# A change to a kernel

A Trainium2 kernel in raw Bass. Each change is traced through the code before it is run; then its result is given, and at the end why.

## The inputs

From the reference program:

~~~python
D_MODEL = 2048
BATCH = 1
SEQ = 128
DEPTH = 2
DEC_BATCH = 1
DEC_SEQ = 128
PAST_LEN = 128
GRID_W = 64
HEAD_DIM = 64
BLK = 128
A_HEADS = 8
A_KV_HEADS = 2
A_GROUP = A_HEADS // A_KV_HEADS
WIN = 128
DIFF_HEADS = 4
DIFF_V_DIM = 2 * HEAD_DIM
NA_HEADS = 8
NA_ROWS = 8
NA_COLS = 16
F_GROUPS = 4
F_GROUP_W = 128
N_BRANCH = 4
BR_W = A_HEADS * HEAD_DIM
IN_W = A_HEADS * HEAD_DIM + 2 * A_KV_HEADS * HEAD_DIM + 2 * DIFF_HEADS * 2 * HEAD_DIM + DIFF_HEADS * DIFF_V_DIM + 3 * NA_HEADS * HEAD_DIM + F_GROUPS * F_GROUP_W
N_GROUPS = 4
EXP_PER_GROUP = 4
N_EXPERTS = N_GROUPS * EXP_PER_GROUP
TOP_K = 2
D_EXPERT = 256
ROPE_BASE = 10000.0
EPS = 1e-6
NEG = -1e30
kernel_name = 'hybrid_diffusion_prefix_trunk_step'
F32 = jnp.float32
_drawn_inputs = setup_inputs
def setup_inputs(seed: int = 0) -> dict:
    key = jax.random.key(seed)
    ks = iter(jax.random.split(key, 40))
    def nrm(shape, scale=1.0):
        return jax.random.normal(next(ks), shape, F32) * scale
    D = D_MODEL
    return {
        'x_prompt': nrm((BATCH, SEQ, D)),
        'x_sample': nrm((DEC_BATCH, DEC_SEQ, D)),
        'cache_attn_k': nrm((DEC_BATCH, DEPTH, PAST_LEN, A_KV_HEADS, HEAD_DIM)),
        'cache_attn_v': nrm((DEC_BATCH, DEPTH, PAST_LEN, A_KV_HEADS, HEAD_DIM)),
        'cache_diff_k': nrm((DEC_BATCH, DEPTH, PAST_LEN, DIFF_HEADS, 2, HEAD_DIM)),
        'cache_diff_v': nrm((DEC_BATCH, DEPTH, PAST_LEN, DIFF_HEADS, DIFF_V_DIM)),
        'cache_na_k': nrm((DEC_BATCH, DEPTH, PAST_LEN, NA_HEADS, HEAD_DIM)),
        'cache_na_v': nrm((DEC_BATCH, DEPTH, PAST_LEN, NA_HEADS, HEAD_DIM)),
        'c': nrm((DEC_BATCH, D)),
        'c_ctx': nrm((D,)),
        'w_mod': nrm((DEPTH, D, 6 * D), D ** -0.5),
        'b_mod': nrm((DEPTH, 6 * D), 0.01),
        'norm1_g': 1.0 + nrm((DEPTH, D), 0.05),
        'w_in': nrm((DEPTH, D, IN_W), D ** -0.5),
        'attn_sink': nrm((DEPTH, A_HEADS)),
        'diff_lambda': nrm((DEPTH, 4, HEAD_DIM), 0.1),
        'diff_sub_g': 1.0 + nrm((DEPTH, DIFF_V_DIM), 0.05),
        'na_rpb': nrm((DEPTH, NA_HEADS, 2 * NA_ROWS - 1, 2 * NA_COLS - 1), 0.1),
        'w_branch': nrm((DEPTH, N_BRANCH, BR_W, D), BR_W ** -0.5),
        'w_gate': nrm((DEPTH, D, N_BRANCH * D), D ** -0.5),
        'b_gate': nrm((DEPTH, N_BRANCH * D), 0.01),
        'w_out': nrm((DEPTH, D, D), D ** -0.5),
        'norm2_g': 1.0 + nrm((DEPTH, D), 0.05),
        'w_router_group': nrm((DEPTH, D, N_GROUPS), D ** -0.5),
        'b_router_group': nrm((DEPTH, N_GROUPS), 0.01),
        'w_router_expert': nrm((DEPTH, D, N_EXPERTS), D ** -0.5),
        'b_router_expert': nrm((DEPTH, N_EXPERTS), 0.01),
        'w_exp_gate': nrm((DEPTH, N_EXPERTS, D, D_EXPERT), D ** -0.5),
        'w_exp_up': nrm((DEPTH, N_EXPERTS, D, D_EXPERT), D ** -0.5),
        'w_exp_down': nrm((DEPTH, N_EXPERTS, D_EXPERT, D), D_EXPERT ** -0.5),
        'final_g': 1.0 + nrm((D,), 0.05),
    }
def setup_inputs(seed=0):
    import zlib
    import numpy as np
    out = dict(_drawn_inputs(seed))
    spreads = {}
    factors = {'b_gate': 3.48,
     'b_router_group': 3.093,
     'attn_sink': 8.0,
     'na_rpb': 2.879,
     'b_router_expert': 3.01}
    for name, (base, spread) in spreads.items():
        noise = np.random.default_rng([zlib.crc32(name.encode()), seed]).standard_normal(out[name].shape)
        drawn = base * np.exp(spread * noise) if base else spread * noise
        out[name] = __import__('jax').numpy.asarray(drawn.astype(out[name].dtype))
    for name, factor in factors.items():
        out[name] = (out[name] * factor).astype(out[name].dtype)
    return out
~~~

## The kernel

This version passes the check below. Parts that the changes do not touch are left out, as marked.

~~~python
import math
from contextlib import ExitStack
import numpy as np
import concourse.bass as bass
from concourse import mybir
F32 = mybir.dt.float32
F32R = mybir.dt.float32r
U32 = mybir.dt.uint32
I32 = mybir.dt.int32
ALU = mybir.AluOpType
ACT = mybir.ActivationFunctionType
AX = mybir.AxisListType
P = 128
TILES = 2
PROMPT, SAMPLE = 0, 1
COLS = 512
KB = 4
RAW_SLOTS = 4
SPLIT_SLOTS = 2
# ... lines 20 to 23 left out
EPS = 1e-6
# ... lines 25 to 32 left out
        self.at = {}
        self.loop = None
        self.first = False
    def next(self, name):
        k = self.at.get(name, 0)
        self.at[name] = k + 1
        if self.loop is None:
            return k
        register, first, start, rates = self.loop
        return (register - first) * rates.get(name, 0) + k
    def done(self, name):
        k = self.next(name)
        self.at[name] -= 1
        return k
# ... lines 47 to 97 left out
    places, at = {}, 0
# ... lines 99 to 102 left out
def trunk(nc, io, places, sizes):
    D = io["x_prompt"].shape[2]
    DEPTH = io["attn_sink"].shape[0]
    NK = D // P
    NE, DE, IN_W = sizes
    NCH = D // COLS
    MODS = 6 * D // COLS
    UPC = NK // KB
    FIRST = 2 * D // COLS
    def mod_stage(l, stage):
        spans = {"fourier": [(l, MODS - 4, MODS - 3)], "attention": [(l, MODS - 3, MODS)]}
        if l + 1 < DEPTH:
            spans = {"fourier": [(l, MODS - 4, MODS - 2)], "attention": [(l, MODS - 2, MODS), (l + 1, 0, 4)],
                     "norm": [(l + 1, 4, FIRST)]}
# ... lines 117 to 120 left out
    STORES = 1 + 2 * NCH
    STAGES = ("fourier", "attention", "norm", "turn back")
    MOD_ORDER = [(0, c) for c in range(FIRST)] + [m for l in range(DEPTH) for s in STAGES for m in mod_stage(l, s)]
# ... lines 124 to 129 left out
    DOWN = GROUP_N * NCH
    LAYER_CHUNKS = IN_CHUNKS + 1 + (2 * 4 + NCH) * NCH + NE + DOWN
    ROWS = 2 * KB
    EARLY = range(3, 3 + SPLIT_SLOTS * HALVES)
    W_OUT_SLOTS = {"unit": NCH} | {f"{n}{i}": NCH // RAW_SLOTS for n in ("in", "split") for i in range(RAW_SLOTS)}
    LAM = [0.8 - 0.6 * math.exp(-0.3 * l) for l in range(DEPTH)]
    with ExitStack() as ctx:
        spot = [(nc.sbuf_base + 31) // 32 * 32]
        def place(name, shape, dtype=F32, at=None):
            size = 4 * int(np.prod(shape[1:]))
            where = spot[0] if at is None else at
            t = nc.alloc_sbuf_tensor_at(name, shape, dtype, offset=where)
            if at is None:
                spot[0] += (size + 31) // 32 * 32
            return t
# ... lines 145 to 148 left out
        x = place("x", [P, TILES, D])
# ... lines 150 to 155 left out
        region = spot[0]
# ... lines 157 to 160 left out
        final_gain = place("final_gain", [P, D], at=mix)
        in_mod_w = place("in_mod_w", [P, 2, KB, COLS], at=region)
        in_mod_acc = place("in_mod_acc", [P, DENSE, 2, COLS], at=region + 16384)
        gate_mod_w = [place(f"gate_mod_w{i}", [P, KB, COLS], at=a) for i, a in enumerate((region + 32768, mix + 8192))]
        gate_mod_acc = place("gate_mod_acc", [P, 2, 2, COLS], at=mix)
        spot[0] += 4 * TILES * D
        hid_high = place("hid_high", [P, NE * 2, TILES, P], F32R, at=region)
        hid_low = place("hid_low", [P, NE * 2, TILES, P], F32R, at=region + 4 * NE * 2 * TILES * P)
        gate_row = place("gate_row", [P, TILES, D], at=mix)
        mixer_row = place("mixer_row", [P, TILES, D], at=region + 40960)
# ... lines 171 to 176 stand in the diff
        e_buf = place("e_buf", [P, 2, 1024])
        ones_at = spot[0] - 8192
        sig = place("sig", [P, TILES, COLS], at=spot[0] - 8192)
        prod = place("prod", [P, TILES, COLS], at=spot[0] - 4096)
# ... lines 181 to 194 left out
        gains = place("gains", [P, 2 * DEPTH, NK])
        scale_t = place("scale_t", [P, NK, TILES])
        cond = place("cond", [P, NK, 32])
        sub_g = place("sub_g", [P, DEPTH])
        sinks = place("sinks", [P, DEPTH, A_H])
        small = place("small", [P, 128])
        spans = place("spans", [P, 2, NE], I32, at=spot[0] - 256)
        numbers = place("numbers", [P, 3 * P], at=region)
        sort = place("sort", [P, TILES, 2 * P], at=region + 2048)
        ranks = place("ranks", [P, 256], at=region + 4096)
        diag = place("diag", [P, 2, COLS], at=full_at)
        sort_windows = place("sort_windows", [P, TILES, GROUP_N, P], at=region + 12288)
        by_token = place("by_token", [P, TILES, D], at=region + 16384)
        unsort_rest = place("unsort_rest", [P, TILES, P], F32R, at=region + 4 * NE * 4 * TILES * P)
# ... lines 209 to 211 left out
        router_b = place("router_b", [P, DEPTH, 20])
        route = place("route", [P, TILES, 96], at=region + 32768 + 240 * NK)
        ones = place("ones", [P, P], at=region + 66560)
        picked = place("picked", [P, TILES, 8])
# ... lines 216 to 221 stand in the diff
        esum = small[:, 32:40]
        rsum = small[:, 40:48]
        esink = small[:, 48:56]
        unit_cond = small[:, 96:104].rearrange("p (k w) -> p k w", w=2)
        sub_sq, sub_rstd = small[:, 56:60], small[:, 60:64]
# ... lines 227 to 241 left out
        chunk_read, gate_ready = sem("chunk_read"), sem("gate_ready")
# ... lines 243 to 250 left out
        squares, mean_ready, root_ready, normed_ready = sem("squares"), sem("mean_ready"), sem("root_ready"), sem("normed_ready")
# ... lines 252 to 260 left out
        sub_squares, sub_mean, sub_root, sub_ready, sub_turned = sem("sub_squares"), sem("sub_mean"), sem("sub_root"), sem("sub_ready"), sem("sub_turned")
# ... lines 262 to 273 left out
        out_sorted_high, out_back, added = sem("out_sorted_high"), sem("out_back"), sem("added")
# ... lines 275 to 303 left out
        def _(sp):
# ... lines 305 to 324 left out
            sp.dma_start(normed[0:NK, 0, 0:P], io["c_ctx"].rearrange("(k p) -> k p", p=P)).then_inc(start_in, 16)
            sp.dma_start(normed[NK:2 * NK, 0, 0:P], io["c"].rearrange("a (k p) -> (a k) p", p=P)).then_inc(start_in, 16)
            for l in range(DEPTH):
                sp.dma_start(normed[0:MODS * 4, 0, (1 + l) * P:(2 + l) * P],
                             io["b_mod"][l].rearrange("(k p) -> k p", p=P)).then_inc(start_in, 16)
            for l in range(DEPTH):
                for i, n in enumerate(("norm1_g", "norm2_g")):
                    r = (2 * l + i) * NK
                    sp.dma_start(normed[r:r + NK, 0, 3 * P:4 * P],
# ... lines 334 to 340 left out
            for l in range(DEPTH):
# ... lines 342 to 345 left out
            for l in range(DEPTH):
                def operands():
                    if l:
                        sp.wait_ge(added, NCH * l)
# ... lines 350 to 377 left out
                def mixers():
                    beside = mod_stage(l, "fourier") + mod_stage(l, "attention")
                    load_mods(beside[:1])
                    sp.wait_ge(chunk_read, LAYER_CHUNKS * l + IN_CHUNKS + 1)
# ... lines 382 to 395 left out
                def gates(n):
                    for b in range(4):
                        for j in range(UPC):
                            load(unit("w_gate", (n + (l * 4 + b) * NCH) * UPC + j))
# ... lines 400 to 416 left out
                        load(unit("w_branch", n + (l * 4 + b) * NCH))
                        if b == 1 and not at.first:
                            w_out(n - 1)
                def gate_mod(n, e):
                    load_dense([z[:, :, :] for z in gate_mod_w], l * MODS + GATE_MODS + NCH * (e // UPC) + n, e % UPC)
                def w_out(quarter):
                    for m in range(NCH):
                        load(unit("w_out", (m + l * NCH) * UPC + quarter))
                at.rounds(sp, NCH, gates, W_OUT_SLOTS)
                w_out(NCH - 1)
# ... lines 427 to 431 left out
                def routing():
                    sp.dma_start(numbers[:, :], io["numbers"]).then_inc(numbers_in, 16)
                    load_mods(mod_stage(l, "norm") + mod_stage(l, "turn back"))
# ... lines 435 to 444 left out
                def down(n):
                    for j in range(NE * DE // P // KB):
                        load(unit("w_exp_down", (n + l * NCH) * (NE * DE // P // KB) + j))
                at.rounds(sp, NCH, down)
            sp.wait_ge(added, NCH * DEPTH)
            sp.dma_start(final_gain[:, :], io["final_g"].rearrange("(a n) -> a n", a=1).broadcast_to([P, D])).then_inc(final_in, 16)
# ... lines 451 to 454 left out
            sp.wait_ge(cache_stored, 16 * 6 * DEPTH)
        @block.scalar
        def _(act):
            at = Cursor()
            def split_high(width=COLS):
                slot, part = at.parity("unit", RAW_SLOTS), at.parity("unit", SPLIT_SLOTS)
# ... lines 461 to 463 left out
                for h in range(HALVES):
                    need(act, unit_used, (u - SPLIT_SLOTS) * HALVES + h + 1)
                    ks = slice(h * HALF, (h + 1) * HALF)
                    act.activation(high_w[:, part, ks, 0:width], raw_w[:, slot, ks, 0:width], ACT.Copy).then_inc(high_ready, 1)
            def split_early(half):
                if half == 0:
                    act.wait_ge(raw_in[at.parity("unit", RAW_SLOTS)], at.done(f"in{at.parity('unit', RAW_SLOTS)}") * 16 + 16)
                slot, part, u = at.parity("unit", RAW_SLOTS), at.parity("unit", SPLIT_SLOTS), at.done("unit")
                act.wait_ge(unit_used, (u - SPLIT_SLOTS) * HALVES + half + 1)
                ks = slice(half * HALF, (half + 1) * HALF)
                act.activation(high_w[:, part, ks, :], raw_w[:, slot, ks, :], ACT.Copy).then_inc(high_ready, 1)
                if half == HALVES - 1:
                    at.next("unit")
                    at.next(f"in{slot}")
# ... lines 478 to 489 stand in the diff
                    act.wait_ge(norm_full, at.next("norm_group") + 1)
                    act.activation(in_high[:, g * KB:(g + 1) * KB, t, :],
                                   full[:, i % 2, :].rearrange("p (k n) -> p k n", n=P), ACT.Copy).then_inc(norm_high, 1)
# ... lines 493 to 505 stand in the diff
                    act.wait_ge(unit_used, (at.done("unit") - after) * HALVES)
                    for t in range(TILES):
                        dst, src = proj[:, t, bass.ds(col, width)], banks[copy_proj.pair * 2 + t][:, 0:width]
# ... lines 509 to 514 left out
                        copied.then_inc(chunk_read, 1)
                at.at["chunk"] = at.at.get("chunk", 0) - 1
                mods_done()
                def w_in_pair(i):
                    for h in range(2):
# ... lines 520 to 524 left out
                        else:
                            at.next("chunk")
# ... lines 527 to 541 left out
                for t in (SAMPLE, PROMPT):
                    n = at.next("fourier")
                    act.wait_ge(f_first, n + 1)
                    for g in range(2):
                        for part, scale in ((0, 1.0 / P), (1, -1.0 / P)):
                            src = banks[g][:, :].rearrange("p (g c n) -> p g c n", g=2, c=2)[:, :, part, :]
                            dst = e_buf[:, t, g * 512:(g + 1) * 512].rearrange("p (g c n) -> p g c n", g=2, c=2)[:, :, part, :]
# ... lines 549 to 564 left out
                def exps(G):
# ... lines 566 to 572 left out
                    for r in range(4):
                        bank, c = score_row(G, r, t)
                        k = 4 * (G % 2) + r
                        done = act.activation(e_buf[:, G % 2, r * w:(r + 1) * w], bank[:, c:c + w], ACT.Exp,
                                              bias=neg_top[:, k:k + 1], accum_out=esum[:, k:k + 1])
# ... lines 578 to 592 left out
                for G, (j, b, t, g) in enumerate(GROUPS):
# ... lines 594 to 600 left out
                    elif g == 1:
                        n = at.next("sub")
                        act.wait_ge(pv_done, NG * l + G + 1)
                        for h in range(B_H):
# ... lines 605 to 612 stand in the diff
                        copy_qk(j + 2)
                def gate_pair(b):
                    return (l * LAYER_CHUNKS + IN_CHUNKS + 1 + 2 * b) % 2
                def sigmoids(b, after, done_s, width=COLS):
                    act.wait_ge(unit_used, (at.done("unit") - after) * HALVES)
                    need(act, chunk_read, at.done("chunk") - 1)
# ... lines 619 to 623 left out
                def gates(n):
                    for b in range(4):
# ... lines 626 to 634 left out
                        at.next("chunk")
                        split_high()
                        sigmoids(gate_pair(b), 1, chunk_read)
                        at.next("chunk")
# ... lines 639 to 651 left out
                def w_out_splits():
                    for m in range(NCH):
                        split_high()
                        at.next("chunk")
                at.rounds(act, NCH, gates, W_OUT_SLOTS | {"chunk": NCH, "merged": TILES})
                split_high()
                split_high()
                merged_copies()
                split_high()
# ... lines 661 to 668 stand in the diff
                    act.activation(by_token[:, i % 2, i // 2 * COLS:(i // 2 + 1) * COLS], banks[i % 2][:, :], ACT.Copy).then_inc(back_copied, 1)
                for i in range(2):
                    copy_back(i)
                act.wait_ge(route_top, 2 * l + 1)
                for t in range(TILES):
                    done = act.activation(route[:, t, 64:68], route[:, t, 0:4], ACT.Exp, bias=route[:, t, 41:42],
                                          accum_out=route[:, t, 42:43])
# ... lines 676 to 680 left out
                mods_done.units += UPC * len(mod_stage(l, "norm") + mod_stage(l, "turn back"))
# ... lines 682 to 698 left out
                def gate_values(pair, after):
                    act.wait_ge(unit_used, (at.done("unit") - after) * HALVES)
                    need(act, chunk_read, at.done("chunk") - 1)
# ... lines 702 to 708 left out
                def window_piece(j, first):
                    at.next("window")
                    if first is not None:
                        act.wait_ge(unit_used, (at.done("unit") - UPC + 1) * HALVES)
                        ks = slice(j * KB, (j + 1) * KB)
                        act.activation(win_high[:, ks, :], by_slot[:, ks, bass.ds(first, P)], ACT.Copy).then_inc(window_high, 1)
                def experts(g):
                    first = None if at.first else act.value_load(spans[0:1, 0, bass.ds(g * PER, 1)], min_val=0, max_val=P)
                    for h in range(PER):
# ... lines 718 to 737 left out
                        at.next("chunk")
# ... lines 739 to 756 left out
                def down_pair(i):
                    for h in range(2):
                        for g in range(GROUP_N):
# ... lines 760 to 763 left out
                            else:
                                at.next("sorted_out")
                            at.next("chunk")
# ... lines 767 to 774 stand in the diff
            def split_low(width=COLS, beside=None):
                slot, part = at.parity("unit", RAW_SLOTS), at.parity("unit", SPLIT_SLOTS)
                u = at.next("unit")
                for h in range(HALVES):
                    dve.wait_ge(high_ready, u * HALVES + h + 1)
                    ks = slice(h * HALF, (h + 1) * HALF)
                    dve.tensor_tensor(low_w[:, part, ks, 0:width], raw_w[:, slot, ks, 0:width],
                                      high_w[:, part, ks, 0:width].bitcast(F32), ALU.subtract).then_inc(low_ready[slot], 1)
# ... lines 783 to 792 left out
            def dense_product(acc, weights, row, fresh):
                if fresh:
                    return dve.tensor_scalar(acc, weights, row, None, ALU.mult)
                return dve.scalar_tensor_tensor(acc, weights, row, acc, ALU.mult, ALU.add)
            def dense_store(layer, c, chunks, sums):
                dve.wait_ge(dense_summed, at.next("dense_store") + 1)
                own = mod[:, layer, bass.ds(4 * c, 4 * chunks), :]
                dve.tensor_tensor(own, own, sums.rearrange("p (k w) -> p k w", w=2), ALU.add).then_inc(dense_stored, 1)
            def split_early(half):
                slot, part, u = at.parity("unit", RAW_SLOTS), at.parity("unit", SPLIT_SLOTS), at.done("unit")
                dve.wait_ge(high_ready, u * HALVES + half + 1)
                ks = slice(half * HALF, (half + 1) * HALF)
                dve.tensor_tensor(low_w[:, part, ks, :], raw_w[:, slot, ks, :], high_w[:, part, ks, :].bitcast(F32),
# ... lines 806 to 813 left out
            def mod_store(layer, c):
# ... lines 815 to 817 left out
                dve.tensor_tensor(own, own, mod_bank[:, 0:8].rearrange("p (k w) -> p k w", w=2), ALU.add).then_inc(mod_stored, 1)
            def mod_step(units):
                for unit in range(max(units, 1)):
                    if at.done("mod_store") < at.done("mod_copy"):
                        mod_store(*MOD_ORDER[at.done("mod_store")])
                    if units:
                        at.at["mod_unit"] = at.done("mod_unit") + 1
                    if at.done("mod_unit") // UPC > at.done("mod_copy"):
# ... lines 826 to 835 stand in the diff
                if l or which:
                    root_mean_square()
                dve.drain()
                dve.scalar_tensor_tensor(scale_t[:, :, :], mod[:, l, scale:scale + NK, :], 1.0,
                                         gains[:, gain, :].unsqueeze(2).broadcast_to([P, NK, 2]), ALU.add, ALU.mult)
                def low(i):
                    t, g = i // KB, i % KB
                    dve.wait_ge(norm_high, at.next("norm_low") + 1)
                    dst = slice(g * KB, (g + 1) * KB)
                    dve.tensor_tensor(in_low[:, dst, t, :], full[:, i % 2, :].rearrange("p (k n) -> p k n", n=P),
                                      in_high[:, dst, t, :].bitcast(F32), ALU.subtract).then_inc(norm_low, 1)
                def scaled(t):
                    dve.tensor_scalar(normed[:, t, :], x[:, t, :], rstd[:, t:t + 1], None, ALU.mult).then_inc(normed_ready, 1)
                scaled(0)
                for i in range(2 * KB):
# ... lines 851 to 854 left out
                    for k in range(KB):
                        kk = g * KB + k
                        dst = by_token_t[:, kk, t, :] if which else full[:, i % 2, k * P:(k + 1) * P]
                        done = dve.tensor_scalar(dst, turn_banks[i % 2][:, k * P:(k + 1) * P],
                                                 scale_t[:, kk, t:t + 1], mod[:, l, shift + kk, t:t + 1], ALU.mult, ALU.add)
# ... lines 860 to 871 left out
            dve.tensor_copy(mod[:, :, :, :].rearrange("p l k w -> p (l k) w"),
                            mod_bank[:, 32:32 + DEPTH * MODS * 4].unsqueeze(2).broadcast_to([P, DEPTH * MODS * 4, 2]))
            dve.tensor_copy(gains[:, :, :].rearrange("p l k -> p (l k)"), mod_bank[:, 224:224 + 4 * NK])
            dve.tensor_tensor(cond[:, :, 0:2].rearrange("p k w -> p w k"),
                              mod_bank[:, 0:2 * NK].rearrange("p (w k) -> p w k", w=2),
                              sig[:, 0, 0:2 * NK].rearrange("p (w k) -> p w k", w=2), ALU.mult).then_inc(cond_ready, 1)
            root_mean_square()
# ... lines 879 to 883 left out
            dve.wait_ge(vectors_in, 16 * 4 * DEPTH)
            for l in range(DEPTH):
                dve.tensor_scalar(sub_g[:, l:l + 1], sub_g[:, l:l + 1], 1.0 - LAM[l], None, ALU.mult)
            for l in range(DEPTH):
                norm(l, 0)
                def w_in_pair(i):
# ... lines 890 to 902 left out
                    at.next("chunk")
                    at.next("chunk")
# ... lines 905 to 907 left out
                at.next("chunk")
                dve.wait_ge(chunk_read, LAYER_CHUNKS * l + IN_CHUNKS + 1)
                cos, sin = (constant("rope")[:, i * 32:(i + 1) * 32].rearrange("p (x f) -> p x f", x=2) for i in range(2))
                for a, n in ((AQ, 10), (BQ, 16)):
# ... lines 912 to 916 left out
                    dve.tensor_tensor(u, one, s, ALU.mult)
                    dve.tensor_tensor(v, two, s, ALU.mult)
                    dve.drain()
                    dve.tensor_tensor(one, one, c, ALU.mult)
                    dve.tensor_tensor(two, two, c, ALU.mult)
                    dve.drain()
                    dve.tensor_tensor(one, one, v, ALU.subtract)
                    dve.tensor_tensor(two, two, u, ALU.add).then_inc(roped, 1)
# ... lines 925 to 927 left out
                dve.tensor_tensor(quad[:, :, 0, :], quad[:, :, 0, :], quad[:, :, 1, :], ALU.mult)
                dve.drain()
                dve.tensor_reduce(lam_sum, quad[:, :, 0, :], AX.X, ALU.add).then_inc(lam_sum_ready, 1)
                dve.wait_ge(hankel_in, 64 * (l + 1))
                dve.tensor_tensor(hankel[:, :, :], hankel[:, :, :], mask.unsqueeze(1).broadcast_to([P, C_H, P]), ALU.add).then_inc(hankel_ready, 1)
                def out_rest(first, step, t, source, scale=None):
                    n = at.next("out")
                    dve.wait_ge(out_high, n + 1)
                    s = slice(first, first + step * (source.shape[1] - 1) + 1, step)
                    if scale is None:
                        done = dve.tensor_tensor(br_low[:, s, t, :], source, br_high[:, s, t, :].bitcast(F32), ALU.subtract)
                    else:
                        done = dve.scalar_tensor_tensor(br_low[:, s, t, :], source, scale, br_high[:, s, t, :].bitcast(F32),
                                                        ALU.mult, ALU.subtract)
# ... lines 942 to 950 left out
                dve.tensor_scalar(lam, lam, LAM[l], None, ALU.add)
                def tops(G):
# ... lines 953 to 965 left out
                    dve.tensor_scalar(neg_top[:, k:k + 4], top[:, k:k + 4], -1.0, None, ALU.mult).then_inc(top_ready, 1)
                def weights(G):
# ... lines 968 to 970 left out
                    if b == "A":
                        dve.tensor_tensor(esum[:, k:k + 4], esum[:, k:k + 4], esink[:, k:k + 4], ALU.add)
                        dve.drain()
                    dve.reciprocal(rsum[:, k:k + 4], esum[:, k:k + 4])
                    dve.drain()
                    e = e_buf[:, G % 2, 0:4 * w].rearrange("p (r n) -> p r n", n=w)
                    if b == "B":
                        odd = rsum[:, k + 1:k + 4:2]
                        dve.tensor_scalar(odd, odd, lam, None, ALU.mult)
                        dve.drain()
                        for h in range(2):
                            dve.tensor_scalar(e[:, 2 * h + 1, :], e[:, 2 * h + 1, :], rsum[:, k + 2 * h + 1:k + 2 * h + 2], None, ALU.mult)
                        dve.drain()
                        for h in range(2):
                            done = dve.scalar_tensor_tensor(e[:, 2 * h, :], e[:, 2 * h, :], rsum[:, k + 2 * h:k + 2 * h + 1],
                                                            e[:, 2 * h + 1, :], ALU.mult, ALU.subtract)
                    else:
                        done = dve.tensor_tensor(e, e, rsum[:, k:k + 4].unsqueeze(2).broadcast_to([P, 4, w]), ALU.mult)
# ... lines 989 to 992 left out
                for G, (j, b, t, g) in enumerate(GROUPS):
# ... lines 994 to 997 left out
                        weights(G + 1)
                    if b != "B":
                        first, step = (g, 2) if b == "A" else (8 + 2 * g, 1)
                        out_rest(first, step, t, banks[4][:, 0:2 * P].rearrange("p (k n) -> p k n", n=P))
# ... lines 1002 to 1010 stand in the diff
                                          sub_rstd.unsqueeze(2).broadcast_to([P, B_H, P]), ALU.mult).then_inc(sub_ready, 1)
                        out_rest(4, 1, t, banks[4][:, :].rearrange("p (k n) -> p k n", n=P), scale=sub_g[:, l:l + 1])
                    mod_step(0)
                def merge(pair, b, n, after):
                    at.next("chunk")
                    dve.drain()
                    dve.wait_ge(chunk_read, at.next("chunk"))
# ... lines 1018 to 1020 left out
                    cols = bass.ds(n * COLS, COLS)
                    for t in range(TILES):
                        dst = merged[:, t, :] if b == 0 else prod[:, t, :]
                        done = dve.tensor_tensor(dst, banks[2 * pair + t][:, :], sig[:, t, :], ALU.mult)
                    if b:
                        dve.drain()
                        done = dve.tensor_tensor(merged[:, :, :], merged[:, :, :], prod[:, :, :], ALU.add)
                    done.then_inc(chunk_read, 1)
# ... lines 1029 to 1031 left out
                def add_to_x(m, after):
                    at.next("chunk")
# ... lines 1034 to 1036 left out
                    cols = slice(m * COLS, (m + 1) * COLS)
                    for t in range(TILES):
                        dve.tensor_tensor(prod[:, t, :], banks[2 * pair + t][:, :], mixer_row[:, t, cols], ALU.mult)
                    dve.drain()
                    dve.tensor_tensor(x[:, :, cols], x[:, :, cols], prod[:, :, :], ALU.add).then_inc(chunk_read, 1)
# ... lines 1042 to 1060 left out
                def gate_mod_store(c, n):
                    dense_store(l, GATE_MODS + NCH * c + n, 1, mod_bank[:, 8 * c:8 * c + 8])
                def gates(n):
                    r = at.next("bg")
                    for b in range(4):
                        later = b or not at.first
                        for j in range(UPC):
# ... lines 1068 to 1075 left out
                            if b == 2 and j < 2 and not at.first:
                                add_to_x(NCH - 2 + j, 2)
# ... lines 1078 to 1094 left out
                at.at["chunk"] = LAYER_CHUNKS * l + IN_CHUNKS + 1
                at.rounds(dve, NCH, gates, {n: k for n, k in W_OUT_SLOTS.items() if n == "unit"} | {"chunk": NCH + 2, "merged": TILES, "dense_store": 1})
                split_low()
                split_low()
                merge(proj_pair(3), 3, NCH - 1, 2)
# ... lines 1100 to 1106 left out
                gate_mod_store(1, NCH - 1)
# ... lines 1108 to 1110 left out
                norm(l, 1, len(mod_stage(l, "norm")) * UPC // (2 * KB))
                dve.wait_ge(routed, l + 1)
                logits = banks[4][:, 0:64].rearrange("p (t n) -> p t n", t=2)
                for a, n, c in ((0, 4, 0), (8, 16, 4)):
                    dve.tensor_tensor(route[:, :, a:a + n], logits[:, :, c:c + n],
                                      router_b[:, l, c:c + n].unsqueeze(1).broadcast_to([P, 2, n]), ALU.add)
                dve.drain()
                def best(cols):
                    for t in range(TILES):
                        dve.max(picked[:, t, :], route[:, t, cols])
                    dve.drain()
                    for t in range(TILES):
                        dve.max_index(picked_at[:, t, :], picked[:, t, :], route[:, t, cols])
                    dve.drain()
                best(slice(0, 8))
                dve.tensor_copy(route[:, :, 40:41], picked_at[:, :, 0:1])
                dve.tensor_scalar(route[:, :, 41:42], picked[:, :, 0:1], -1.0, None, ALU.mult).then_inc(route_top, 1)
# ... lines 1128 to 1137 left out
                dve.tensor_scalar(route[:, :, 48:64], route[:, :, 24:40], 1e30, -1e30, ALU.mult, ALU.add)
                dve.tensor_tensor(route[:, :, 24:40], route[:, :, 24:40], route[:, :, 8:24], ALU.mult)
                dve.drain()
                dve.tensor_tensor(route[:, :, 24:40], route[:, :, 24:40], route[:, :, 48:64], ALU.add)
                dve.drain()
                best(slice(24, 40))
# ... lines 1144 to 1155 left out
                dve.tensor_tensor(place_in, before, ends[:, 0:4].unsqueeze(1).broadcast_to([P, TILES, GROUP_N]), ALU.add)
# ... lines 1157 to 1187 left out
                dve.tensor_tensor(comb[:, :, :], comb[:, :, :], route[:, :, 48:64], ALU.add).then_inc(comb_ready, 1)
# ... lines 1189 to 1205 left out
                def hidden(pair, e):
# ... lines 1207 to 1212 left out
                    done.then_inc(chunk_read, 1)
                def hid_rest(e, bank):
                    dve.wait_ge(hid_high_ready, at.next("hid") + 1)
                    cols = bass.ds(e * 512, 512)
# ... lines 1217 to 1255 left out
                def sorted_rest(pair):
# ... lines 1257 to 1261 left out
                    done.then_inc(chunk_read, 1)
                def add_back(n, out):
                    dve.drain()
                    dve.wait_ge(out_back, at.next("add_back") * GROUP_N + GROUP_N)
                    cols = bass.ds(n * COLS, COLS)
# ... lines 1267 to 1269 left out
                    dve.tensor_tensor(x[:, :, cols], x[:, :, cols], prod[:, :, :], ALU.add).then_inc(added, 1)
# ... lines 1271 to 1292 left out
            for t in range(TILES):
                dve.scalar_tensor_tensor(x[:, t, :], x[:, t, :], rstd[:, t:t + 1], final_gain[:, :], ALU.mult, ALU.mult).then_inc(final_scaled, 1)
        @block.tensor
        def _(pe):
            at = Cursor()
            def chunk(highs, lows, first_block, blocks, width=COLS, bias=None):
                pair = at.parity("chunk", 2)
                need(pe, chunk_read, at.next("chunk") - 1)
                for j in range(blocks // KB):
                    part, slot = at.parity("unit", SPLIT_SLOTS), at.parity("unit", RAW_SLOTS)
# ... lines 1303 to 1357 left out
            def norm(mods=0, routes=False):
                for i in range(2 * KB):
                    t, g = i // KB, i % KB
                    n = at.next("norm_group")
                    if g == 0:
                        pe.wait_ge(normed_ready, at.next("norm") + 1)
# ... lines 1364 to 1375 left out
            pe.wait_ge(start_in, 16 * (3 + DEPTH + 2 * DEPTH))
# ... lines 1377 to 1379 left out
            turn(mod_bank, 224, normed[0:4 * NK, 0, 3 * P:4 * P], 4 * NK).then_inc(start_turned, 1)
# ... lines 1381 to 1386 left out
            for l in range(DEPTH):
# ... lines 1388 to 1396 left out
                pe.wait_ge(chunk_read, LAYER_CHUNKS * l + IN_CHUNKS + 1)
# ... lines 1398 to 1531 left out
                def gates(n):
                    for b in range(4):
# ... lines 1534 to 1537 left out
                        if b == 0 and not at.first:
                            pe.wait_ge(chunk_read, at.done("chunk") - 1)
# ... lines 1540 to 1551 left out
                pe.wait_ge(chunk_read, at.done("chunk"))
# ... lines 1553 to 1625 left out
                def hid_turn(bank, half):
                    n = at.next("hid")
                    pe.wait_ge(chunk_read, at.done("chunk") - half)
# ... lines 1629 to 1633 left out
                def expert_chunk(turned_bank, piece, row, windows):
                    pair = at.parity("chunk", 2)
                    need(pe, chunk_read, at.next("chunk") - 1)
                    for j in range(UPC):
# ... lines 1638 to 1645 left out
                        part, slot = at.parity("unit", SPLIT_SLOTS), at.parity("unit", RAW_SLOTS)
                        at.next("unit")
                        u = at.next(f"split{slot}")
                        for k in range(KB):
# ... lines 1650 to 1652 left out
                            high, low = high_w[:, part, k, :], low_w[:, part, k, :]
# ... lines 1654 to 1680 left out
                def down_units(pair, g, windows):
                    for unit in (2 * g, 2 * g + 1):
                        part, slot = at.parity("unit", SPLIT_SLOTS), at.parity("unit", RAW_SLOTS)
                        at.next("unit")
                        u = at.next(f"split{slot}")
                        for k in range(KB):
# ... lines 1687 to 1690 left out
                            for z in windows:
                                out = banks[2 * pair + z][:, :]
                                pe.matmul(out, hid_high[:, kk, z, :], high_w[:, part, k, :], start=first, stop=False)
                                pe.matmul(out, hid_high[:, kk, z, :], low_w[:, part, k, :], start=False, stop=False)
                                done = pe.matmul(out, hid_low[:, kk, z, :], high_w[:, part, k, :], start=False, stop=last)
# ... lines 1696 to 1706 left out
                def back(out, g, sorted_chunks):
                    pe.wait_ge(chunk_read, sorted_chunks)
                    if g == 0:
                        need(pe, added, at.next("back") - 1)
                    of_windows(counts[g], lambda windows: back_products(out, g, windows))
                def down_pair(i):
                    for h in range(2):
                        for g in range(GROUP_N):
                            pair = at.parity("chunk", 2)
                            need(pe, chunk_read, at.next("chunk") - 1)
                            of_windows(counts[g], lambda windows: down_units(pair, g, windows))
                            if g or h or not at.first:
                                back(back_banks[h if g else (h + 1) % 2], (g - 1) % GROUP_N, at.done("chunk") - 1)
                at.rounds(pe, NCH // 2, down_pair)
# ... lines 1721 to 1727 stand in the diff
                for i in range(ROWS):
                    t, g = i // KB, i % KB
                    need(pool, row_summed, 2 * ROWS * l + i - 1 if i > 1 else 0)
                    for k in range(KB):
# ... lines 1732 to 1737 stand in the diff
                    t, g = i // KB, i % KB
                    need(pool, row_summed, 2 * KB * (2 * l + 1) + i - 1 if i > 1 else 0)
                    for k in range(KB):
# ... lines 1741 to 1746 stand in the diff
    const, places, pick, numbers = shape_constants()
    nc = bacc.Bacc("TRN2", target_bir_lowering=False, num_devices=1, dynamic_dma_scratch_size=64)
    arrays = {n: np.ascontiguousarray(a) for n, a in inputs.items()}
    rpb = arrays["na_rpb"]
# ... lines 1751 to 1753 left out
    def units(name, w):
        k, n = w.shape[-2:]
        cols = min(COLS, n)
        w = w.reshape(-1, k // (KB * P), KB, P, n // cols, cols)
        arrays[name] = np.ascontiguousarray(w.transpose(0, 4, 1, 3, 2, 5)).reshape(-1, P, KB * cols)
# ... lines 1759 to 1777 left out
    io = {n: nc.dram_tensor("in_" + n, a.shape, F32, kind="ExternalInput").ap() for n, a in arrays.items()}
    io |= {n: nc.dram_tensor("out_" + n, s, F32, kind="ExternalOutput").ap() for n, s in outs.items()}
# ... lines 1780 to 1782 left out
~~~

## The check

Each version is built for the chip and then run in the instruction-level simulator with its race detector on. The run must end, and the outputs must be finite and agree with the reference within bounds. A version can fail by a data race, a semaphore race, a deadlock, NaN or inf, wrong values, a read of memory that it has not written, or a refusal by the build. The simulator fills memory that was never written with NaN and refuses most reads of bytes that still belong to an earlier tile.

## Change 1, to the kernel above

~~~diff
--- before.py
+++ after.py
@@ -171,6 +171,7 @@
         merged_t_high = place("merged_t_high", [P, KB, TILES, P], F32R, at=region + 57344)
         merged_t_low = place("merged_t_low", [P, KB, TILES, P], F32R, at=region + 61440)
         normed = place("normed", [P, TILES, D], at=region + 4 * NE * 4 * TILES * P - 16384)
+        square = place("square", [P, TILES, D], at=region + 16384)
         router_raw = place("router_raw", [P, NK, 20], at=region + 32768)
         qk_t = place("qk_t", [P, 2, 12, P], at=mix)
         hankel = place("hankel", [P, C_H, P], at=mix + 8 * 12 * P)
@@ -216,6 +217,8 @@
         picked_at = place("picked_at", [P, TILES, 8], U32)
         assert spot[0] <= nc.sbuf_usable_end, spot[0] - nc.sbuf_usable_end
         sum_sq, rstd = small[:, 0:2], small[:, 2:4]
+        parts_sq = small[:, 64:68].rearrange("p (a t) -> p a t", a=2)
+        minus_half = small[:, 72:76]
         lam_sum, lam_exp, lam = small[:, 4:6], small[:, 6:8], small[:, 8:9]
         top = small[:, 16:24]
         neg_top = small[:, 24:32]
@@ -478,12 +481,11 @@
             def mods_done():
                 act.wait_ge(mod_used, mods_done.units)
             mods_done.units = UPC * FIRST
-            def root_mean_square():
+            LAST = D - COLS
+            def sum_squares(part):
+                cols = slice(LAST, D) if part else slice(0, LAST)
                 for t in range(TILES):
-                    act.activation(normed[:, t, :], x[:, t, :], ACT.Square, accum_out=sum_sq[:, t:t + 1]).then_inc(squares, 1)
-                    act.drain()
-                act.wait_ge(mean_ready, at.next("norm") + 1)
-                act.activation(rstd, rstd, ACT.Sqrt).then_inc(root_ready, 1)
+                    act.activation(square[:, t, cols], x[:, t, cols], ACT.Square, accum_out=parts_sq[:, part, t:t + 1]).then_inc(squares, 1)
             def norm():
                 for i in range(2 * KB):
                     t, g = i // KB, i % KB
@@ -493,13 +495,11 @@
             act.wait_ge(start_turned, 1)
             act.activation(sig[:, 0, 0:2 * NK], mod_bank[:, 0:2 * NK], ACT.Sigmoid).then_inc(cond_sig, 1)
             act.wait_ge(x_ready, 32)
-            root_mean_square()
+            sum_squares(0)
+            sum_squares(1)
             act.wait_ge(pick_in, 16)
             act.activation(pick[:, :, :], proj[0:36, 0, 0:4 * P].rearrange("p (b n) -> p b n", b=4), ACT.Copy).then_inc(pick_ready, 1)
             for l in range(DEPTH):
-                if l:
-                    act.wait_ge(added, NCH * l)
-                    root_mean_square()
                 norm()
                 def copy_proj(col, width, after):
                     at.next("chunk")
@@ -605,8 +605,6 @@
                             done = act.activation(p_t[:, h, :], banks[4][:, h * P:(h + 1) * P], ACT.Square,
                                                   accum_out=sub_sq[:, h:h + 1])
                         done.then_inc(sub_squares, 1)
-                        act.wait_ge(sub_mean, n + 1)
-                        act.activation(sub_rstd, sub_rstd, ACT.Sqrt).then_inc(sub_root, 1)
                         act.wait_ge(sub_turned, n + 1)
                         out_copy(4, 1, t, banks[4][:, :].rearrange("p (k n) -> p k n", n=P), scale=sub_g[:, l:l + 1])
                     if g == 1 and j + 2 < len(jobs()):
@@ -661,8 +659,10 @@
                 split_high()
                 at.at["chunk"] += NCH
                 at.at["row"] = 2 * ROWS * l + ROWS
+                act.wait_ge(chunk_read, at.done("chunk") - 1)
+                sum_squares(0)
                 act.wait_ge(chunk_read, at.done("chunk"))
-                root_mean_square()
+                sum_squares(1)
                 at.at["norm_group"] += 2 * KB
                 def copy_back(i):
                     act.wait_ge(back_turned, at.next("back_turned") + 1)
@@ -767,8 +767,10 @@
                 at.at["sorted_out"] = at.at.get("sorted_out", 0) - 1
                 at.rounds(act, NCH // 2, down_pair)
                 sorted_out((first_pair + 1) % 2, 0)
-            act.wait_ge(added, NCH * DEPTH)
-            root_mean_square()
+                act.wait_ge(added, NCH * l + NCH - 1)
+                sum_squares(0)
+                act.wait_ge(added, NCH * l + NCH)
+                sum_squares(1)
         @block.vector
         def _(dve):
             at = Cursor()
@@ -826,10 +828,10 @@
                         mod_copy()
             def root_mean_square():
                 n = at.next("norm")
-                dve.wait_ge(squares, 2 * n + 2)
-                dve.tensor_scalar(sum_sq, sum_sq, 1.0 / D, EPS, ALU.mult, ALU.add)
-                dve.drain()
-                dve.reciprocal(rstd, sum_sq).then_inc(mean_ready, 1)
+                dve.wait_ge(squares, 4 * n + 4)
+                dve.tensor_tensor(sum_sq, parts_sq[:, 0, :], parts_sq[:, 1, :], ALU.add)
+                dve.drain()
+                dve.tensor_scalar(sum_sq, sum_sq, 1.0 / D, EPS, ALU.mult, ALU.add).then_inc(mean_ready, 1)
                 dve.wait_ge(root_ready, n + 1)
             def norm(l, which, mod_units=0):
                 shift, scale, gain = 48 * which, 48 * which + 16, 2 * l + which
@@ -1002,9 +1004,7 @@
                     elif g == 1:
                         n = at.next("sub")
                         dve.wait_ge(sub_squares, n + 1)
-                        dve.tensor_scalar(sub_sq, sub_sq, 1.0 / P, EPS, ALU.mult, ALU.add)
-                        dve.drain()
-                        dve.reciprocal(sub_rstd, sub_sq).then_inc(sub_mean, 1)
+                        dve.tensor_scalar(sub_sq, sub_sq, 1.0 / P, EPS, ALU.mult, ALU.add).then_inc(sub_mean, 1)
                         dve.wait_ge(sub_root, n + 1)
                         dve.tensor_tensor(p_t[:, 0:B_H, :],
                                           banks[4][:, :].rearrange("p (h n) -> p h n", n=P),
@@ -1721,7 +1721,16 @@
                 back(back_banks[1], GROUP_N - 1, at.done("chunk"))
         @block.gpsimd
         def _(pool):
+            def norm_root(n):
+                pool.wait_ge(mean_ready, n + 1)
+                pool.tensor_tensor(rstd, sum_sq, minus_half[:, 0:TILES], ALU.pow).then_inc(root_ready, 1)
+            pool.memset(minus_half, -0.5)
+            pool.drain()
+            norm_root(0)
             for l in range(DEPTH):
+                for n in range(2 * l, 2 * l + 2):
+                    pool.wait_ge(sub_mean, n + 1)
+                    pool.tensor_tensor(sub_rstd, sub_sq, minus_half, ALU.pow).then_inc(sub_root, 1)
                 pool.wait_ge(pv_done, NG * (l + 1))
                 pool.wait_ge(dense_stored, STORES * l + 1)
                 pool.memset(ones[:, :], 1.0)
@@ -1732,6 +1741,7 @@
                         done = pool.tensor_scalar(diag[:, i % 2, k * P:(k + 1) * P], ident,
                                                   mod[:, l, 32 + g * KB + k, t:t + 1], None, ALU.mult)
                     done.then_inc(mixer_diag_ready, 1)
+                norm_root(2 * l + 1)
                 pool.wait_ge(routed, l + 1)
                 pool.wait_ge(mod_stored, MOD_ORDER.index((l, MODS - 1)) + 1)
                 for i in range(2 * KB):
@@ -1741,6 +1751,7 @@
                         done = pool.tensor_scalar(diag[:, i % 2, k * P:(k + 1) * P], ident,
                                                   mod[:, l, 80 + g * KB + k, t:t + 1], None, ALU.mult)
                     done.then_inc(gate_diag_ready, 1)
+                norm_root(2 * l + 2)
 def kernel(**inputs):
     import concourse.bacc as bacc
     from concourse.bass_utils import run_bass_kernel_spmd
~~~

### Trace

1. The hunks, in order.
- `square` is placed at `region + 16384`.
- `parts_sq` is `small[:, 64:68]` and `minus_half` is `small[:, 72:76]`.
- ScalarE's `root_mean_square` becomes `sum_squares(part)`, which writes `square` and `parts_sq` and increments `squares`. The Sqrt is removed.
- The start calls both parts, and the call at the top of each layer goes.
- The wait on `sub_mean` and the Sqrt on `sub_rstd` go from ScalarE.
- Before the second norm, part 0 waits for one `chunk_read` less than part 1.
- At layer end, the parts wait on `added` for `NCH*l + 3` and `NCH*l + 4`.
- VectorE waits `squares >= 4n+4`, adds the parts, scales, and increments `mean_ready`. Its reciprocals are gone.
- GpSimd gains `norm_root`, a memset of `minus_half`, and the two sub roots per layer.

2. Counts of `squares`. Each `sum_squares` increments by `TILES` = 2, so a norm gives 4. The calls are one pair at the start and two pairs per layer: with DEPTH = 2 that is 5 norms and 20 increments. VectorE's waits are 4, 8, 12, 16 and 20. GpSimd runs `norm_root` for n = 0, then 1 and 2, then 3 and 4. The counts agree, and each semaphore has one incrementing engine.

3. Could GpSimd block? In layer 0 it takes `norm_root(0)`, then `sub_mean` 1 and 2, then `pv_done`. The B groups hold two heads each (four score rows), so `g == 1` occurs once per t, two subs per layer, which matches `range(2 * l, 2 * l + 2)`. VectorE's `sub_mean` needs only `sub_squares` from ScalarE. After the mixer diagonals GpSimd takes `norm_root(2l+1)`, whose input follows the last `add_to_x`. Only then comes `routed`, which follows that norm. `norm_root(2l+2)` follows the last gate diagonals and precedes the next layer's sub work. No cycle appears in the printed lines.

4. Is `square` safe at layer end? It covers region bytes 16384 to 32767. `hid_high` covers 0 to 32767 (16·2·2·128·4), so `square` lies over its rows 16 to 31, which `down_units` reads for g = 2 and 3. `added >= 3` for layer 0 can hold while PE is in the fourth column chunk, since `back` of chunk 2's last group runs after g = 0 of chunk 3. However, ScalarE reaches `sum_squares(0)` only after `sorted_out((first_pair + 1) % 2, 0)`, which copies the last down chunk. Its body and wait are left out. As the evacuation of the last product, it has to follow PE's finished reads of `hid_high`. Nothing printed contradicts that.

5. `square` before the second norm. `mixer_row` covers 40960 to 57343 and the merged transposes start at 57344, so neither meets 16384 to 32767. The old scratch `normed` (49152 to 65535) did meet `mixer_row`; the move removes that overlap. `by_token` shares the address, but ScalarE writes it afterwards in `copy_back`, behind a wait on `back_turned`. Part 0 reads x columns 0 to 1535 after the third `add_to_x`, while the fourth writes 1536 to 2047: disjoint. Other tenants of these bytes are in left-out lines.

6. Operands on GpSimd. `sum_sq`, `rstd`, `sub_sq` and `minus_half` are all in SBUF, so the PSUM ban stated by the Trainium skill ("GPSIMD Engine Reference") is not touched. On `ALU.pow` the Trainium skill does not say. Shapes are [128, 2] and [128, 4] on all sides. The memset of `minus_half` is followed by `pool.drain()` and precedes every use.

7. Who else owns columns 64 to 95 of `small`? The named views stop at `sub_rstd` (60:64) and resume at `unit_cond` (96:104), so 64 to 95 look free. The next allocation is the question:
`small = place("small", [P, 128])`
`spans = place("spans", [P, 2, NE], I32, at=spot[0] - 256)`
`small` is 512 bytes, a multiple of 32, so after it `spot[0]` is its start + 512, and `spans` begins at its byte 256, column 64. `spans` is 2·16·4 = 128 bytes, columns 64 to 95. Lines 195 to 208 are printed without a gap, so no other placement moves `spot[0]` between the two. Thus `spans[:, 0, 0:16]` is columns 64 to 79, and `minus_half` is `spans[:, 0, 8:12]`.

8. Is that part of `spans` really used? ScalarE executes `act.value_load(spans[0:1, 0, bass.ds(g * PER, 1)], min_val=0, max_val=P)` for the groups. With four experts per group, g = 0, 1, 2, 3 reads indices 0, 4, 8, 12, i.e. columns 64, 68, 72, 76. Index 8 is `minus_half[0, 0]`. The load needs the group's first window slot, an integer 0 to 128, so routing has to store it there in each layer, after the second norm. The store itself is in left-out lines; the load shows that at least partition 0 of column 72 must receive it.

9. Follow the values. Norms 0 and 1 run before any routing and see -0.5, as do layer 0's subs. In layer 0 routing then replaces column 72 by an integer between 0 and 128. Read as fp32 that bit pattern is zero or a subnormal near 1e-43. The memset is outside the layer loop and never repeats. `norm_root(2)` computes `pow(sum_sq, minus_half[:, 0:TILES])`: for partition 0 and tile 0 the exponent is about 0 and the result is 1 instead of 1/rms. Layer 1's subs read that column too and go the same way; if the store covers more partitions or columns, more tokens do. The result is finite.

10. Does it reach the output? `norm_root(4)` serves the last scaling, `x * rstd * final_gain`. With rstd near 1, the affected token leaves unnormalised, and layer 1's input norm was wrong as well. Residual x has grown through the layer's mixer and experts, so its rms has no reason to be 1.

11. Could it be a race first? The old exponent is read by GpSimd before `root_ready`, which VectorE awaits before routing starts. The next read follows a later `mean_ready`, after the layer's `added`. `parts_sq` (columns 64 to 67) is overwritten mid-layer before routing and at the end after the experts, so those accesses look ordered too. The overlap is ordered and simply destroys the constant.

12. Weighing: the counts close, the `square` overlap is held back by ScalarE's own order, and the one certain fault is `minus_half` under `spans`. It is deterministic and finite from the first norm of layer 1 to the final norm, so a mismatch with the reference is to be expected.

Verdict before the run: it gives wrong values (chance of passing: 5 in 100).

### Result

The version read memory that it had not written, or went out of bounds.

~~~text
RuntimeError: Attempt to read data for sbuf tensor small_101 (id: 58) accessed memory that's potentially conflicting with
  - spans_102 (line 141, 
~~~

## Trying a fix

Steps 7 to 9 found it: `small_101` and `spans_102` share columns 64 to 95, where `parts_sq` and `minus_half` were put. The message is cut after "line 141" and names no column. Both views need columns outside `spans` and the printed views; 120 to 127 likely serve.

~~~diff
--- before.py
+++ after.py
@@ -218,6 +218,6 @@
         assert spot[0] <= nc.sbuf_usable_end, spot[0] - nc.sbuf_usable_end
         sum_sq, rstd = small[:, 0:2], small[:, 2:4]
-        parts_sq = small[:, 64:68].rearrange("p (a t) -> p a t", a=2)
-        minus_half = small[:, 72:76]
+        parts_sq = small[:, 120:124].rearrange("p (a t) -> p a t", a=2)
+        minus_half = small[:, 124:128]
         lam_sum, lam_exp, lam = small[:, 4:6], small[:, 6:8], small[:, 8:9]
         top = small[:, 16:24]
~~~

Columns 120 to 127 lie past `spans`, which ends at column 95, and past `unit_cond` at 96 to 103, so the routing store no longer reaches either view. Shapes, counts and the space total stay as they were. The risk is a view or placement in a left-out line on these columns, or a second fault in `square`, whose other tenants are partly unprinted. The end of `small` makes the first unlikely, and a pass is more likely than not. Chance of passing: 76 in 100.

The patched version passed the check.

The pass confirms that moving `parts_sq` and `minus_half` off the columns of `spans` cures the fault; the patched version was not run on a chip. It adds no order and gives up nothing of the change. That columns 120 to 127 are free was a guess at left-out lines; the pass shows no clash there. The placement of `square` passed as part of the whole and was not tested alone.

## Why change 1 failed

The check refuses most reads of bytes that another tensor placed over them has taken since. Before the change, no printed view of `small` lay on the columns of `spans`, so the two names could share those bytes.

The message does not name the instruction. Likely it is a read of `minus_half` in `norm_root(2)`, after layer 0's routing: that constant is written once, whereas `parts_sq` is rewritten for every norm. A chip would likely be harmed too: the integer that routing has to store at index 8 (the store is not printed) replaces -0.5 as an exponent (not run).

The trace in hindsight. Steps 7 and 8 hold on the overlap and its arithmetic, and step 9 on the likely first bad read. Step 12 went wrong in naming the outcome: "finite", "a mismatch with the reference". It treated the reused bytes as readable under the old name, so the run ends at the read, before the outputs are compared. Step 11's "simply destroys the constant" has the same gap: ordering the accesses does not restore ownership.

Step 5 said that the other tenants of `square`'s bytes are in left-out lines, but `in_mod_acc` is printed at `region + 16384` and was passed over; the patched version keeps both placements and passed. Step 8 counted a load for g = 0, but `first = None if at.first else` skips the load in the first round; the load of index 8 at g = 2 is not affected. Step 9's effect on values describes a chip and was not run. Step 4 inferred the order from the last evacuation rather than from a printed wait; the patched version keeps the same waits there, and it passed.

To carry over. When a change takes new columns of a shared scratch tensor, compute the byte range of every tensor placed over it with `at=`. If a constant written once is read again after its bytes were written under another name, forecast a refused read in this simulator, not merely wrong values.
